# A change to a kernel

A Trainium2 kernel in Tile. Each change is traced through the code before it is run; then its result is given, and at the end why.

## The inputs

From the reference program:

~~~python
D_MODEL = 1024
BATCH = 1
SEQ = 512
DEPTH = 2
HEAD_DIM = 64
N_HEADS_A = D_MODEL // HEAD_DIM
WIDTH_A = N_HEADS_A * HEAD_DIM
N_Q_HEADS_B = D_MODEL // HEAD_DIM
N_KV_HEADS_B = 4
GROUP_B = N_Q_HEADS_B // N_KV_HEADS_B
WIDTH_B = N_Q_HEADS_B * HEAD_DIM
KV_WIDTH_B = N_KV_HEADS_B * HEAD_DIM
WINDOW = 128
Q_BLOCK = 128
ROT_DIM = HEAD_DIM // 4
ROPE_THETA = 500000.0
EPS = 1e-6
N_A_LAYERS = DEPTH // 2
N_B_LAYERS = DEPTH - N_A_LAYERS
DEPTH_2 = 1
D_MIX = D_MODEL
HG_HEADS = 4
HG_DK = 128
HG_DV = 128
HG_WIDTH = HG_HEADS * HG_DV
HG_CHUNK = 64
SA_HEADS = 4
SA_HEAD_DIM = 64
SA_WIDTH = SA_HEADS * SA_HEAD_DIM
IDX_HEADS = 8
IDX_DIM = 32
IDX_TOPK_MAX = 256
IDX_TOPK_DIV = 4
CV_WIDTH = D_MIX - HG_WIDTH - SA_WIDTH
CV_WIDTH_FILTER = 31
D_FF = 4 * D_MODEL
N_MOD = 6
NEG_BIG = -1e30
TINY = 1e-30
D_IN = sum(IN_SIZES)
_drawn_inputs = setup_inputs
def setup_inputs(seed=0):
    out = dict(first_inputs(seed))
    for name, value in second_inputs(seed + 1).items():
        if name != "x":
            out[name + "_2"] = value
    return out
def setup_inputs(seed=0):
    import zlib
    import numpy as np
    out = dict(_drawn_inputs(seed))
    spreads = {}
    factors = {'norm_a_g': 7.429,
     'b_forget': 4.405,
     'qnorm_a_g': 8.0,
     'knorm_a_g': 8.0,
     'kv_norm_g': 8.0,
     'knorm_b_g': 8.0,
     'norm_b_g': 8.0,
     'qnorm_b_g': 8.0,
     'sinks': 64.0,
     'norm_mix_w_2': 31.368,
     'hg_onorm_w_2': 64.0,
     'cv_b_2': 200.0,
     'cv_ln_w_2': 200.0,
     'cv_ln_b_2': 200.0,
     'ada_b_2': 7.212,
     'norm_mlp_w_2': 8.0,
     'cv_w_2': 12.502,
     'mlp_w1_2': 7.846,
     'mlp_w2_2': 7.245}
    for name, (base, spread) in spreads.items():
        noise = np.random.default_rng([zlib.crc32(name.encode()), seed]).standard_normal(out[name].shape)
        drawn = base * np.exp(spread * noise) if base else spread * noise
        out[name] = __import__('jax').numpy.asarray(drawn.astype(out[name].dtype))
    for name, factor in factors.items():
        out[name] = (out[name] * factor).astype(out[name].dtype)
    return out
~~~

## The kernel

This version passes the check below. Parts that the changes do not touch are left out, as marked.

~~~python
from contextlib import ExitStack
import numpy as np
import concourse.bass as bass
import concourse.tile as tile
from concourse import mybir
from concourse._compat import with_exitstack
F32 = mybir.dt.float32
F32R = mybir.dt.float32r
BF16 = mybir.dt.bfloat16
U8 = mybir.dt.uint8
I32 = mybir.dt.int32
AF = mybir.ActivationFunctionType
ALU = mybir.AluOpType
AX = mybir.AxisListType
PSUM = bass.MemoryType.PSUM
DRAM = bass.MemoryType.DRAM
EPS = 1e-6
BIG = 1e30
NEG_BIG = -1e30
TINY = 1e-30
MAGIC = 12582912.0
COLS = {}
# ... lines 23 to 27 left out
NCOLS = _n
ROWS = {}
# ... lines 30 to 34 left out
NROWS = _n
CONST = {}
# ... lines 37 to 40 left out
NCONST = _n
def _two_pi_parts():
    rest, parts = 2 * np.pi, []
    for _ in range(4):
        e = np.floor(np.log2(rest))
        c = np.floor(rest / 2.0 ** (e - 11)) * 2.0 ** (e - 11)
        parts.append(float(c))
        rest -= c
    return parts
@with_exitstack
def decoder_kernel(ctx: ExitStack, tc: tile.TileContext, a: dict, out: bass.AP, upto="all"):
    nc = tc.nc
    te, ve, ac, gp, sy = nc.tensor, nc.vector, nc.scalar, nc.gpsimd, nc.sync
    const = ctx.enter_context(tc.tile_pool(name="const", bufs=1))
    s8 = ctx.enter_context(tc.tile_pool(name="s8", bufs=12))
    wpool = ctx.enter_context(tc.tile_pool(name="wpool", bufs=1))
    work = ctx.enter_context(tc.tile_pool(name="work", bufs=1))
    small = ctx.enter_context(tc.tile_pool(name="small", bufs=1))
    psum = ctx.enter_context(tc.tile_pool(name="psum", bufs=1, space=PSUM))
    dram = ctx.enter_context(tc.tile_pool(name="dram", bufs=1, space=DRAM))
    def S8(shape, dt, name):
        return s8.tile(shape, dt, name=name, tag="s8")
    def W2(name, shape=(128, 512), dt=F32, tag="w2"):
        return work.tile(list(shape), dt, name=name, tag=tag, bufs={"w2": 7, "pt": 3}[tag])
    def S4(shape, name, dt=F32):
        return work.tile(list(shape), dt, name=name, tag="s4", bufs=7)
    def U4(name):
        return S4([128, 1024], name)
    def after(i, dep):
        tc.add_manual_dep(i.ins, dep.ins.name, mybir.DependencyInfo(mybir.DependencyClass.NoSync,
                          mybir.DependencyReason.DATA), reason="not before it is needed")
    def R4(name):
        return work.tile([128, 1024], F32, name=name, tag="r4", bufs=3)
    def SM(w, name):
        return small.tile([128, w], F32, name=name, tag=f"sm{w}", bufs=12 if w <= 8 else {16: 1, 24: 3, 32: 6}[w])
    def PM(name, shape=(128, 512), tag="mm"):
        return psum.tile(list(shape), F32, name=name, tag=tag, bufs={"mm": 3, "ss": 2, "tt": 2, "oo": 1}[tag])
    vlast = [None]
    def note(eng, i):
        if eng is ve:
            vlast[0] = i
        return i
    def ts(eng, o, i, s1, op0, s2=None, op1=None, **kw):
        if op1 is None:
            return note(eng, eng.tensor_scalar(o, i, s1, None, op0=op0, **kw))
        return note(eng, eng.tensor_scalar(o, i, s1, s2, op0=op0, op1=op1, **kw))
    def tt(eng, o, x, y, op):
        return note(eng, eng.tensor_tensor(o, x, y, op=op))
    def stt(o, x, s, y, op0, op1, **kw):
        return note(ve, ve.scalar_tensor_tensor(o, x, s, y, op0=op0, op1=op1, **kw))
    xs = [U4("xx") for _ in range(4)]
    sy.dma_start(xs[0], a["x"][0])
    ident = const.tile([128, 128], F32, name="ident")
    masks = W2("masks")[:, 0:384]
    causb = const.tile([128, 128], BF16, name="causb")
    bandb = const.tile([128, 256], BF16, name="bandb")
    cols = const.tile([128, NCOLS], F32, name="cols")
    sy.dma_start(ident, a["const"][:, 0:128])
    def col(name, j=0, n=1):
        o = COLS[name][0]
        return cols[:, o + j:o + j + n]
    def row_dma(dst, name, j=0, n=None, eng=None):
        o, w = ROWS[name]
        n = w if n is None else n
        src = a["rows"][0:1, o + j:o + j + n]
        return (eng or ac).dma_start(dst, src.to_broadcast([128, n]))
    nag = R4("nag")
    wq0 = [wpool.tile([128, 2, 512], F32, name="raw", tag="raw", bufs=3) for _ in range(3)]
# ... lines 109 to 114 left out
    sy.dma_start(cols, a["cols"])
    sy.dma_start(masks, a["const"][:, 128:512])
    rsm = const.tile([128, 88], F32, name="rsm")
    row_dma(rsm, "sink", 0, 88, eng=sy)
    pos_i = const.tile([128, 4], I32, name="pos_i")
    sy.dma_start(pos_i, a["pos"])
    def late_consts(dep):
        for c in ("qga", "qgb"):
            o = COLS[c][0]
            after(ts(ve, cols[:, o:o + 1], cols[:, o:o + 1], -0.125, ALU.mult), dep)
        after(ve.tensor_copy(identb, ident), dep)
        after(ve.tensor_copy(causb, masks[:, 0:128]), dep)
        after(ve.tensor_copy(bandb, masks[:, 128:384]), dep)
    identb = const.tile([128, 128], BF16, name="identb")
    mhalf = const.tile([128, 16], F32, name="mhalf")
    gp.memset(mhalf, -0.5)
    ones1 = const.tile([128, 1], F32, name="ones1")
    gp.memset(ones1, 1.0)
    warm = const.tile([128, 1], F32, name="warm")
    ac.activation(warm, ones1, AF.Square)
    qsc = const.tile([128, 1], F32, name="qsc")
    gp.memset(qsc, -0.125)
    def low_keys(name):
        t = S8([128, 4, 512], F32R, name)
        gp.memset(t[64:128, 0:4:2].bitcast(F32), 0.0)
        gp.memset(t[0:64, 1:4:2].bitcast(F32), 0.0)
        return t
    def rstd(ss, w, n, name, f=1.0):
        m = SM(w, name + "m")
        ts(ve, m, ss, f / n, ALU.mult, f * EPS, ALU.add)
        r = SM(w, name + "r")
        tt(gp, r, m, mhalf[:, 0:w], ALU.pow)
        return r
    ropes = {}
    def rope_tables():
        pf = SM(4, "pf")
        after(ve.tensor_copy(pf, pos_i), lastn)
        ang = SM(32, "ang")
        tt(ve, ang.rearrange("p (t j) -> p t j", j=8), pf[:, :, None].to_broadcast([128, 4, 8]),
           rsm[:, None, 80:88].to_broadcast([128, 4, 8]), ALU.mult)
        n = SM(32, "n")
        ts(ve, n, ang, 1.0 / (2 * np.pi), ALU.mult, MAGIC, ALU.add)
        ts(ve, n, n, MAGIC, ALU.subtract)
        nh = SM(32, "nh")
        ts(ve, nh, n, 1.0 / 2048, ALU.mult, MAGIC, ALU.add)
        ts(ve, nh, nh, MAGIC, ALU.subtract, 2048.0, ALU.mult)
        nl = SM(32, "nl")
        tt(ve, nl, n, nh, ALU.subtract)
        r = ang
        for c in _two_pi_parts():
            for part in (nh, nl):
                r2 = SM(32, "rr")
                stt(r2, part, -c, r, ALU.mult, ALU.add)
                r = r2
        lim = 3.1415925
        rs = SM(32, "rs")
        ts(ve, rs, r, lim, ALU.min, -lim, ALU.max)
        rc = SM(32, "rc")
        ts(ve, rc, r, float(np.pi / 2), ALU.add)
        m = SM(32, "mm_")
        ts(ve, m, rc, float(np.pi), ALU.is_gt)
        rc2 = SM(32, "rc2")
        stt(rc2, m, float(-2 * np.pi), rc, ALU.mult, ALU.add)
        rc3 = SM(32, "rc3")
        ts(ve, rc3, rc2, lim, ALU.min, -lim, ALU.max)
        sn = SM(32, "sn")
        ac.activation(sn, rs, AF.Sin)
        cs = SM(32, "cs")
        ac.activation(cs, rc3, AF.Sin)
        sn3 = sn.rearrange("p (t j) -> p t j", j=8)
        cs3 = cs.rearrange("p (t j) -> p t j", j=8)
        for w, nm in ((0, "q"), (1, "k")):
            g1 = rsm[:, None, 16 + 32 * w:24 + 32 * w].to_broadcast([128, 4, 8])
            g2 = rsm[:, None, 24 + 32 * w:32 + 32 * w].to_broadcast([128, 4, 8])
            tab = const.tile([128, 4, 2, 2, 8], F32, name="rope" + nm)
            tt(ve, tab[:, :, 0, 0], cs3, g1, ALU.mult)
            tt(ve, tab[:, :, 0, 1], sn3, g1, ALU.mult)
            tt(ve, tab[:, :, 1, 1], cs3, g2, ALU.mult)
            stt(tab[:, :, 1, 0], sn3, -1.0, g2, ALU.mult, ALU.mult)
            ropes[nm] = tab
    gpa = ()
    spare = {"on": False, "n": 0}
    def split_tiles(c):
        spare["n"] += 1
        if spare["on"] and c == 512 and spare["n"] % 5 == 0:
            t = S8([128, 4, 512], F32R, "whl")
            return t[:, 0:2], t[:, 2:4]
        return [wpool.tile([128, 2, c], F32R, name=n, tag=n, bufs=4) for n in ("wh", "wl")]
    def load_group(src, c=512, g=None, gpl=None, pre=(), deps=()):
        res = []
        for half in range(2):
            for q in range(2):
                if len(res) < len(pre):
                    r = pre[len(res)]
                else:
                    r = wpool.tile([128, 2, c], F32, name="raw", tag="raw", bufs=3)
# ... lines 211 to 223 left out
    def mm3(o, pairs):
        n = len(pairs)
        for i, ((lh, ll), (rh, rl)) in enumerate(pairs):
            te.matmul(o, lh, rh, start=i == 0, stop=False)
            te.matmul(o, lh, rl, start=False, stop=False)
            te.matmul(o, ll, rh, start=False, stop=i == n - 1)
    def gemm_t(xt, w, tb, o, ks=range(8), c0=0):
        xh, xl = xt
        n = o.shape[-1]
        mm3(o, [((xh[k // 4][:, k % 4, tb * 128:tb * 128 + 128], xl[k // 4][:, k % 4, tb * 128:tb * 128 + 128]),
                 (w[k // 2][0][:, k % 2, c0:c0 + n], w[k // 2][1][:, k % 2, c0:c0 + n])) for k in ks])
    def gemm_w(xt, w, c0, m, o, half=None):
        xh, xl = xt
        t = slice(0, 512) if half is None else slice(half * 256, half * 256 + 256)
        mm3(o, [((w[k // 2][0][:, k % 2, c0:c0 + m], w[k // 2][1][:, k % 2, c0:c0 + m]),
                 (xh[k // 4][:, k % 4, t], xl[k // 4][:, k % 4, t])) for k in range(8)])
    def new_xt(name):
        return ([S8([128, 4, 512], F32R, name + f"h{i}") for i in range(2)],
                [S8([128, 4, 512], F32R, name + f"l{i}") for i in range(2)])
    def split_ps(xh, xl, ps):
        return ac.activation(xh, ps, AF.Copy), tt(ve, xl, ps, xh.bitcast(F32), ALU.subtract)
    def to_xt(xt, u, tb, shift=None):
        t = slice(tb * 128, tb * 128 + 128)
        for q in range(2):
            pt = PM("pt", (128, 4, 128), "tt")
            xh, xl = xt[0][q][:, :, t], xt[1][q][:, :, t]
            for k in range(4):
                te.transpose(pt[:, k], u[:, (4 * q + k) * 128:(4 * q + k + 1) * 128], ident)
            if shift is None:
                i = split_ps(xh, xl, pt)
            else:
                for k in range(4):
                    c = shift[:, 4 * q + k:4 * q + k + 1]
                    ac.activation(xh[:, k], pt[:, k], AF.Identity, bias=c)
                    i = stt(xl[:, k], pt[:, k], c, xh[:, k].bitcast(F32), ALU.add, ALU.subtract)
        return i
    last = {}
    def norm_r(h, u, name):
        ss = SM(1, name + "s")
        last["sq"] = ac.activation(u, h, AF.Square, accum_out=ss)
        return rstd(ss, 1, 1024, name)
    mod = const.tile([128, 48], F32, name="mod")
    ada = {"j": 0, "c": None}
    ADEP = int("1")
    def ada_step(n=1):
        if ada["j"] < 48 and ada["c"] is None:
            crow = U4("crow")
            row_dma(crow, "c")
            cact = R4("cact")
            ac.activation(cact, crow, AF.Tanh, scale=0.5)
            stt(cact, cact, 1.0, crow, ALU.add, ALU.mult)
            ts(ve, cact, cact, 0.5, ALU.mult)
            ada["c"] = cact
        for j in range(ada["j"], min(48, ada["j"] + n)):
            w = R4("adaw")
            sy.dma_start(w, a["ada"][j])
            i = ve.tensor_tensor_reduce(w, w, ada["c"], 1.0, 0.0, op0=ALU.mult, op1=ALU.add, accum_out=mod[:, j:j + 1])
            if ADEP and vlast[0] is not None:
                after(i, vlast[0])
            ada["j"] = j + 1
    hd = {}
    for nm in ("a", "b", "c"):
        hd[nm] = dram.tile([128, 4, 1024], F32, name="hd" + nm)
    cd = dram.tile([16, 512], F32, name="cd")
    xta = new_xt("xa")
    for tb in range(4):
# ... lines 290 to 292 left out
        if tb > 0:
            after(last["sq"], sp[0])
        lastn = stt(u, xx, r, nag, ALU.mult, ALU.mult)
        sp = to_xt(xta, u, tb)
        if tb == 0:
            wq0 = load_group(a["wa"][0], pre=wq0, deps=((last["sq"], lastn), (last["sq"], lastn), sp, sp))
            late_consts(lastn)
    pending = []
    KD = "g"
    def flush(keep=0):
        for g in list(pending):
            if next(g, None) is None:
                pending.remove(g)
        while len(pending) > keep:
            for g in list(pending):
                if next(g, None) is None:
                    pending.remove(g)
    def headnorm(ps, nh, name):
        sq = W2("sq")
        ac.activation(sq[:, :nh * 64], ps, AF.Square)
        ss = SM(8, name + "s")
        ve.tensor_reduce(ss[:, :nh], sq[:, :nh * 64].rearrange("p (h d) -> p h d", d=64), axis=AX.X, op=ALU.add)
        m = SM(8, name + "m")
        ts(ve, m[:, :nh], ss[:, :nh], 1.0 / 64, ALU.mult, EPS, ALU.add)
        r = SM(8, name + "r")
        tt(gp, r[:, :nh], m[:, :nh], mhalf[:, :nh], ALU.pow)
        def scaled():
            res = []
            for q in range(nh // 4):
                t = W2("qd", (128, 4, 64))
                tt(ve, t, ps[:, q * 256:q * 256 + 256].rearrange("p (h d) -> p h d", d=64),
                   r[:, 4 * q:4 * q + 4, None].to_broadcast([128, 4, 64]), ALU.mult)
                res.append(t)
            return res
        return scaled
    def rope(q4, tab):
        U = W2("ropeu", (128, 4, 2, 8))
        V = W2("ropev", (128, 4, 2, 8))
        for x0, t, o in ((0, 0, U), (8, 1, V)):
            tt(gp, o, q4[:, :, None, x0:x0 + 8].to_broadcast([128, 4, 2, 8]),
               tab[:, None, t].to_broadcast([128, 4, 2, 8]), ALU.mult)
        tt(gp, q4[:, :, 0:16], U.rearrange("p h a b -> p h (a b)"), V.rearrange("p h a b -> p h (a b)"), ALU.add)
    def forget():
        wr = W2("wfr", (128, 8, 16))
        ac.dma_start(wr, a["wf"])
        wh = W2("wfh", (128, 8, 16), F32R)
        ac.activation(wh, wr, AF.Copy)
        wl = W2("wfl", (128, 8, 16), F32R)
        tt(ve, wl, wr, wh.bitcast(F32), ALU.subtract)
        ps = PM("psf")
# ... lines 343 to 345 left out
        pt = PM("ptz", (128, 64), "tt")
        for tb in range(4):
# ... lines 348 to 352 left out
        ac.activation(u, u, AF.Exp, scale=-1.0)
# ... lines 354 to 363 left out
        pt = PM("ptf", (128, 512), "tt")
        for tb in range(4):
# ... lines 366 to 384 left out
    def pair_t(ts_, parts, tb):
        pt = PM("pt", (128, 4, 128), "tt")
        for q, t in enumerate(ts_):
            for p in range(2):
                te.transpose(pt[:, 2 * q + p], t[:, 2 * p:2 * p + 2].rearrange("p a b -> p (a b)"), ident)
        for q, (g, hi, lo) in enumerate(parts):
            stack(pt[:, 2 * q:2 * q + 2], g, hi, lo, tb)
    def qk_group(xt, w, parts, tab=None, off=None):
        n = 4 * len(parts)
        for tb in range(4):
# ... lines 395 to 400 left out
            def finish(tb=tb, scaled=scaled):
                qd = scaled()
                for t in qd:
                    if tab is not None:
                        rope(t, tab[:, tb])
                yield 1
                pair_t(qd, parts, tb)
                yield None
            pending.append(finish())
            yield
    def qk_mm(o, q, kh, kl, qs, ks, stop):
        te.matmul(o, q[:, qs], kh[:, ks], start=True, stop=False)
        te.matmul(o, q[:, qs], kl[:, ks], start=False, stop=stop)
    def pair_qk(Q, KH, KL, pl):
        def qk(S, s, i, stop):
            n, h = max(256, 128 * (i + 1)), 2 * pl + s
            qk_mm(S[:, :n], Q[:, h], KH[:, h], KL[:, h], slice(i * 128, i * 128 + 128), slice(0, n), stop)
        return qk
    def run(g):
        for _ in g:
            pass
    def v_group(xt, w, dst, c=512):
        for tb in range(4):
            ps = PM("psv")
            gemm_t(xt, w, tb, ps[:, :c])
            flush(2)
            ac.activation(dst[:, tb], ps[:, :c], AF.Copy)
            yield
    def prob(S, pos_row, n, init, nm, l, name):
        Sp = W2("Sp")
        ve.tensor_tensor_reduce(Sp[:, :n], S, pos_row, 1.0, init, op0=ALU.add, op1=ALU.min, accum_out=nm)
        P = W2("P")
        ac.activation(P[:, :n], Sp[:, :n], AF.Exp, bias=nm, scale=-1.0, accum_out=l)
        return P
    def normalise(P, l):
        rl = SM(1, "rl")
        ve.reciprocal(rl, l)
        gp.tensor_scalar(P, P, rl, 1.0, op0=ALU.mult, op1=ALU.mult)
    cnt = [0, int("5")]
    def evac(o, i):
        cnt[0] += 1
        if cnt[0] % cnt[1]:
            ac.activation(o, i, AF.Copy)
        else:
            ve.tensor_copy(o, i)
    def fox_pair(qk, v, p, pos_of, O):
        for i in range(4):
            n = 128 * (i + 1)
            PT = []
            for s in range(2):
                S = PM("S", tag="ss")
                pos_row, tri = pos_of(s, i)
                qk(S, s, i, not tri)
                if tri:
                    te.matmul(S[:, n - 128:n], identb, causb, start=False, stop=True)
                nm, l = SM(1, "nm"), SM(1, "l")
                P = prob(S[:, :n], pos_row, n, 3e38, nm, l, "fx")
                normalise(P[:, :n], l)
                pt = PM("ptp", (128, 4, 128), "tt")
                for j in range(i + 1):
                    te.transpose(pt[:, j], P[:, j * 128:(j + 1) * 128], ident)
                T = W2("PT", (128, 4, 128), tag="pt")
                evac(T[:, :i + 1], pt[:, :i + 1])
                PT.append(T)
            for j in range(i + 1):
                for s in range(2):
                    te.matmul(O[64 * s:64 * s + 64, i * 128:(i + 1) * 128],
                              v[:, j, (2 * p + s) * 64:(2 * p + s + 1) * 64], PT[s][:, j],
                              start=j == 0, stop=j == i)
            yield
    def gate_unit(xt, w, c0):
        ps = PM("psg")
        gemm_w(xt, w, c0, 128, ps)
        t = W2("tg")
        ac.activation(t, ps, AF.Tanh, scale=0.5)
        y = W2("yg")
        return y, ve.scalar_tensor_tensor(y, t, 1.0, ps, op0=ALU.add, op1=ALU.mult)
    def finish_og(xt, k, o_ap, y):
        og = W2("og")
        stt(og, o_ap, 0.5, y, ALU.mult, ALU.mult)
        xh, xl = xt[0][k // 4][:, k % 4], xt[1][k // 4][:, k % 4]
        gp.tensor_scalar(xh, og, 1.0, 0.0, op0=ALU.mult, op1=ALU.add)
        tt(ve, xl, og, xh.bitcast(F32), ALU.subtract)
    xto = ([None, None], [None, None])
    osb = {}
    def gates(xt, wsrc, half, og, o_of, g=None):
        wg = load_group(wsrc, g=g)
        og[0][half] = S8([128, 4, 512], F32R, "ogh")
        og[1][half] = S8([128, 4, 512], F32R, "ogl")
        for m in range(4):
            y, last = gate_unit(xt, wg, 128 * m)
            finish_og(og, 4 * half + m, o_of(m), y)
        return last
    qkt, vt = {}, {}
    def a_qk(r):
        Q, KH = S8([128, 4, 512], F32R, "Q"), S8([128, 4, 512], F32R, "KH")
        KL = low_keys("KL")
        qkt[r] = Q, KH, KL
        yield from qk_group(xta, wq0 if r == 0 else load_group(a["wa"][r]), ((col("qga"), Q, None), (col("kga"), KH, KL)))
    def a_v(half):
        vt[half] = S8([128, 4, 512], F32, "v")
        yield from v_group(xta, load_group(a["wa"][4 + half]), vt[half])
    def a_fox(p):
        r, pl, half = p // 2, p % 2, p // 4
        Q, KH, KL = qkt[r]
        ck = S4([128, 2, 512], "ck")
        for s in range(2):
            ac.dma_start(ck[:, s], cd[2 * p + s:2 * p + s + 1, :].to_broadcast([128, 512]))
        O = PM("O", tag="oo")
        yield from fox_pair(pair_qk(Q, KH, KL, pl), vt[half], p % 4, lambda s, i: (ck[:, s, :128 * (i + 1)], True), O)
        if pl == 0:
            osb[p // 2] = S4([128, 2, 512], "osb")
        ac.activation(osb[p // 2][:, pl], O, AF.Copy)
        yield
    G = {}
    for w in "q0 q0 q0 q0 v0 v0 R F v0 v0 p0 p0 p0 p0 p0 q1 q1 d2 q1 q1 p1 q2 d2 q2 d2 p1 p1 q2 q2 v1 p1 p2 p2 p2 p2 p3 v1 p3 p3 d2 p1 p3 d2 d2 v1 v1 d2 p4 q3 p2 q3 p3 d2 q3 p4 p4 q3 p4 p5 d2 p5 d2 p5 p5 p4 p6 p6 p6 p6 g0 p6 p7 p7 p7 p7 p5 p7 d2 g1 d2".split():
        n = int(w[1]) if len(w) > 1 else 0
        if w == "F":
            flush()
            forget()
        elif w == "R":
            flush()
# ... lines 523 to 525 left out
        elif w[0] == "p":
            if w not in G:
                flush()
                G[w] = a_fox(n)
            next(G[w], None)
        elif w[0] == "g":
            flush()
            lastg = gates(xta, a["wa"][6 + n], n, xto, lambda m, n=n: osb[2 * n + m // 2][:, m % 2])
        else:
            g = G.get(w[:2]) or G.setdefault(w[:2], (a_qk if w[0] == "q" else a_v)(n))
            for _ in range(4 if len(w) == 3 and w[2] == "*" else 1 if len(w) == 2 else int(w[2])):
                next(g, None)
    def residual(xt, wname, src, dst, late, gcast=None, then=None, ks=range(8), gpl=()):
        hs = [S8([128, 2, 1024], F32, "hres") for _ in range(2)]
        for i in range(2):
            for j in range(2):
# ... lines 542 to 559 left out
    def after_a(tb, h):
        if upto == "A":
            sy.dma_start(out[tb], h)
            return
        u = U4("ub")
        r = norm_r(h, u, "nb")
        ts(ve, u, h, r, ALU.mult)
        to_xt(xtb, u, tb)
# ... lines 568 to 573 left out
    vb = S8([128, 4, 512], F32, "vb")[:, :, 0:256]
    nsink = const.tile([128, 16], F32, name="nsink")
# ... lines 576 to 578 left out
    OT, Qm = {}, {}
    cnt[1] = int("1000")
    def b_kv(_):
        yield from qk_group(xtb, load_group(a["wkv"], g=col("kvg", 0, 8)), ((col("kgb"), KHb, KLb),), ropes["k"], vb)
    def b_q(m):
        Qm[m] = [S8([128, 4, 512], F32R, "Qb") for _ in range(2)]
        yield from qk_group(xtb, load_group(a["wb"][m], g=nbg), tuple((col("qgb"), q, None) for q in Qm[m]),
                            ropes["q"])
    def b_attn(m, n):
        Qs = Qm[m]
        if (m, 0) not in OT:
            for i in range(2):
                OT[m, i] = S4([128, 2, 512], "OT")
        k0, nk = (0, 128) if n == 0 else ((n - 1) * 128, 256)
        nm, l = SM(8, "nm8"), SM(8, "l8")
        Ps = [S4([128, 4, 256], "Pb") for _ in range(2)]
        for s in range(2):
            for i2 in range(2):
                S = PM("S", (128, 2, 256), tag="ss")
                for ii in range(2):
                    i = 2 * i2 + ii
                    qk_mm(S[:, ii], Qs[i // 2][:, 2 * (i % 2) + s], KHb[:, 2 * m + s], KLb[:, 2 * m + s],
                          slice(n * 128, n * 128 + 128), slice(k0, k0 + 256), True)
                for ii in range(2):
                    i = 2 * i2 + ii
                    j = s * 4 + i
                    Sp = W2("Spb")
                    ve.tensor_tensor_reduce(Sp[:, :nk], S[:, ii, :nk], bandb[:, 256 - nk:256], 1.0,
                                            nsink[:, m * 8 + j:m * 8 + j + 1], op0=ALU.add, op1=ALU.min,
                                            accum_out=nm[:, j:j + 1])
                    ac.activation(Ps[s][:, i, :nk], Sp[:, :nk], AF.Exp, bias=nm[:, j:j + 1], scale=-1.0,
                                  accum_out=l[:, j:j + 1])
            yield
        e = SM(8, "e8")
        tt(ve, e, nm, rsm[:, m * 8:m * 8 + 8], ALU.add)
        ac.activation(e, e, AF.Exp)
        rl = SM(8, "rl8")
        tt(ve, rl, l, e, ALU.add)
        ve.reciprocal(rl, rl)
        O = PM("Ob", (128, 4, 128), tag="oo")
        nkb = nk // 128
        PTs = {}
        for s in range(2):
            for i in range(4):
                j = s * 4 + i
                gp.tensor_scalar(Ps[s][:, i, :nk], Ps[s][:, i, :nk], rl[:, j:j + 1], 1.0, op0=ALU.mult, op1=ALU.mult)
            for kb in range(nkb):
                pt = PM("ptp", (128, 4, 128), "tt")
                for i in range(4):
                    te.transpose(pt[:, i], Ps[s][:, i, kb * 128:kb * 128 + 128], ident)
                T = W2("PT", (128, 4, 128), tag="pt")
                evac(T, pt)
                PTs[s, kb] = T
            yield
        for kb in range(nkb):
            for s in range(2):
                g = 2 * m + s
                te.matmul(O[64 * s:64 * s + 64], vb[:, n - nkb + 1 + kb, g * 64:g * 64 + 64],
                          PTs[s, kb], start=kb == 0, stop=kb == nkb - 1)
        for i in range(2):
            evac(OT[m, i][:, :, n * 128:(n + 1) * 128], O[:, 2 * i:2 * i + 2])
        yield
    G = {}
    for w in "k0 k0 k0 k0 q0 q0 q0 x01 x01 x01 q0 q1 d2 x01 x01 x02 x03 x02 x03 x03 x03 x03 x02 x00 q1 d2 x02 x00 d2 q1 d2 x02 d2 q1 x00 x11 x10 x11 d2 x00 x00 g0 x11 x13 x11 x13 x12 x11 x12 d2 x12 x12 x10 x13 x12 d2 x13 x10 x10 x13 x10 g1".split():
        n = int(w[1])
        if w[0] == "d":
            ada_step(n)
        elif w[0] == "x":
            if w not in G:
                flush()
                G[w] = b_attn(n, int(w[2]))
            next(G[w], None)
        elif w[0] == "g":
            flush()
            lastg = gates(xtb, a["wb"][2 + n], n, xto, lambda i, n=n: OT[n, i // 2][:, i % 2], g=nbg)
        else:
            g = G.get(w[:2]) or G.setdefault(w[:2], (b_q if w[0] == "q" else b_kv)(n))
            for _ in range(4 if len(w) == 3 and w[2] == "*" else 1 if len(w) == 2 else int(w[2])):
                next(g, None)
    ada_step(max(0, int("40") - ada["j"]))
    ada["c"] = None
    def mod_col(part):
        c = mod[:, part * 8:part * 8 + 8]
        tt(ve, c, c, col("adab", part * 8, 8), ALU.add)
        return c
# ... lines 664 to 682 left out
    def after_b(tb, h):
        if upto == "B":
            sy.dma_start(out[tb], h)
            return
        u = U4("uc")
        r = norm_r(h, u, "nc")
        stt(u, h, r, A1, ALU.mult, ALU.mult)
        to_xt(xtc, u, tb, sh1)
# ... lines 691 to 695 left out
    idc = const.tile([128, 64], F32, name="idc")
    tt(ve, idc, ident[:, 0:64], ident[:, 64:128], ALU.add)
    levm = const.tile([128, 6, 64], U8, name="levm")
# ... lines 699 to 702 left out
    LAG = "v"
    SELP = "p"
    RPO = "v"
    bigc = const.tile([128, 1], F32, name="bigc")
# ... lines 707 to 709 left out
    pos_m = {}
    def score(tb):
        n = 128 * (tb + 1)
        sct = work.tile([128, 2, 512], F32, name="sct", tag="r4", bufs=3)
        sc, cur = sct[:, 0], sct[:, 1]
        for h in range(8):
            S = PM("Si", tag="ss")
            te.matmul(S[:, :n], qst[tb][0:96, h], kst[0:96, 0:tb + 1].rearrange("p a b -> p (a b)"),
                      start=True, stop=True)
            rs = W2("rsi")
            ac.activation(rs[:, :n], S[:, :n], AF.Relu, scale=float(32 ** -0.5))
            wcol = siw[:, tb, h:h + 1]
            if h == 0:
                ts(ve, sc[:, :n], rs[:, :n], wcol, ALU.mult)
            else:
                stt(sc[:, :n], rs[:, :n], wcol, sc[:, :n], ALU.mult, ALU.add)
        gp.affine_select(sc[:, n - 128:n], sc[:, n - 128:n], pattern=[[-1, 128]], compare_op=ALU.is_ge,
                         fill=NEG_BIG, base=0, channel_multiplier=1)
        return sct
# ... lines 729 to 763 left out
    lb = const.tile([128, 4], F32, name="lb")
    tt(ve, lb, lbt, lbt, ALU.subtract)
    oml = const.tile([128, 4], F32, name="oml")
    ts(ve, oml, lb, -1.0, ALU.mult, 1.0, ALU.add)
    xtm = ([None, None], [None, None])
    def mix_out(q, k, o, f=1.0):
        for part in xtm:
            if part[q] is None:
                part[q] = S8([128, 4, 512], F32R, "xm")
        xh, xl = xtm[0][q][:, k], xtm[1][q][:, k]
        last["m"] = ac.activation(xh, o, AF.Copy, scale=f)
        if f == 1.0:
            tt(ve, xl, o, xh.bitcast(F32), ALU.subtract)
        else:
            stt(xl, o, f, xh.bitcast(F32), ALU.mult, ALU.subtract)
    def hg_gates(hh):
# ... lines 780 to 785 left out
        for j in range(2):
# ... lines 787 to 789 left out
            E = W2("E")
# ... lines 791 to 812 left out
        yield
    def hg_values(hh, kG, qv, last):
        gg = S4([128, 4, 256], "gg")
        onr = W2("onr", (128, 256))
# ... lines 817 to 819 left out
        for tb in range(4):
# ... lines 821 to 831 left out
    def hg_head(h, kG, qv, gv, gg):
# ... lines 833 to 835 left out
        of = SM(24, "of")
# ... lines 837 to 849 left out
        AT = W2("AT", (128, 4, 128), tag="pt")
        gp.memset(AT[64:128, :, 0:64], 0.0)
        D = W2("D", (128, 4, 64))
        OFF = S4([128, 6, 128], "OFF")
        def blocks(x, y):
            ps = PM("psA", (128, 4, 64), "ss")
            for c in range(4):
                for s in range(2):
                    t = slice(c * 128 + s * 64, c * 128 + s * 64 + 64)
                    te.matmul(ps[64 * s:64 * s + 64, c], x[:, t], y[:, t], start=True, stop=True)
            return ps
        tt(ve, D, blocks(k, q), idc[:, None, :].to_broadcast([128, 4, 64]), ALU.mult)
        for lev in range(9):
# ... lines 863 to 867 left out
            X = W2("X")
# ... lines 869 to 892 left out
            elif lev == 7:
                for c in range(2):
                    te.matmul(ps[:, c], X[:, 256 * c:256 * c + 128], X[:, 256 * c + 128:256 * c + 256],
                              start=True, stop=True)
                ac.activation(OFF[:, 0:2], ps[:, 0:2], AF.Copy)
            else:
                for c in range(2):
                    te.matmul(ps[:, 2 * c:2 * c + 2], X[:, 128 * c:128 * c + 128], X[:, 256:512],
                              start=True, stop=True)
                ac.activation(OFF[:, 2:6], ps, AF.Copy)
        for s in range(2):
            r = slice(64 * s, 64 * s + 64)
            ac.activation(AT[r, :, r], D[r], AF.Copy)
        yield
        off = {(0, 1): 0, (2, 3): 1, (0, 2): 2, (0, 3): 3, (1, 2): 4, (1, 3): 5}
        O = PM("Oh", (128, 4, 128), tag="oo")
        for i in range(4):
            for j in range(i + 1):
                te.matmul(O[:, i], AT[:, i] if i == j else OFF[:, off[j, i]], gv[:, j, jj * 128:(jj + 1) * 128],
                          start=j == 0, stop=j == i)
        on = W2("on", (128, 4, 128))
        tt(ve, on, O, gg[:, :, jj * 128:(jj + 1) * 128], ALU.mult)
        sq = W2("sq")
        ss = SM(4, "hs")
        for tb in range(4):
            ac.activation(sq[:, tb * 128:tb * 128 + 128], O[:, tb], AF.Square, accum_out=ss[:, tb:tb + 1])
        r = rstd(ss, 4, 128, "hh", 4.0)
        for tb in range(4):
            ac.activation(on[:, tb], on[:, tb], AF.Copy, scale=r[:, tb:tb + 1])
        pt = PM("pth", (128, 4, 128), "tt")
        for tb in range(4):
            te.transpose(pt[:, tb], on[:, tb], ident)
        mix_out(0, h, pt.rearrange("p a b -> p (a b)"))
        yield
    siw = const.tile([128, 4, 8], F32, name="siw")
    svw = qst = kst = glu = sqk = cv = None
    def u_sv():
        nonlocal svw
        wv = load_group(a["w2v"], 264, gpl=gpc)
        svw = S4([128, 4, 256], "svw")
        for tb in range(4):
            ps = PM("psv2")
            gemm_t(xtc, wv, tb, ps[:, :264])
            ac.activation(svw[:, tb], ps[:, :256], AF.Copy)
            ts(ve, siw[:, tb], ps[:, 256:264], float(8 ** -0.5), ALU.mult)
    def u_iq():
        nonlocal qst, kst
# ... lines 940 to 943 left out
        for tb in range(4):
# ... lines 945 to 963 left out
    def u_cu():
# ... lines 965 to 968 left out
        for m in (2, 3, 0, 1):
            ps = PM("psc")
            gemm_w(xtc, wc, 128 * m, 128, ps)
            if m >= 2:
                t = W2("tc")
                ac.activation(t, ps, AF.Tanh, scale=0.5)
                psa.append(t)
            else:
                stt(glu[:, m], psa[m], 1.0, ps, ALU.add, ALU.mult)
    def u_sqk():
        nonlocal sqk
        wqk = load_group(a["w2"][0], gpl=gpc)
        sqk = S8([128, 4, 512], F32R, "Qs"), S8([128, 4, 512], F32R, "KHs"), low_keys("KLs")
        for tb in range(4):
            ps = PM("psqk")
            gemm_t(xtc, wqk, tb, ps)
            t = W2("qd", (128, 2, 4, 64))
            ac.activation(t, ps.rearrange("p (q h d) -> p q h d", q=2, d=64), AF.Copy)
            pair_t((t[:, 0], t[:, 1]), ((qsc, sqk[0], None), (ones1, sqk[1], sqk[2])), tb)
            if tb % 2:
                yield
    def u_dsa(ps):
        for p in ps:
            O = PM("Od", tag="oo")
            yield from fox_pair(pair_qk(*sqk, p), svw, p, lambda s, i: (causb, False) if i == 0 else (pos_m[i], False), O)
            mix_out(1, p, O)
            yield
    def u_cv(ms=(0, 1)):
        nonlocal cv
        if cv is None:
            cv = S4([128, 2, 512], "cv")
        for m in ms:
            w0 = COLS["cvw"][0] + 31 * m
            ts(ve, cv[:, m], glu[:, m], cols[:, w0 + 30:w0 + 31], ALU.mult)
            for j in range(30):
                d = 30 - j
                stt(cv[:, m, d:512], glu[:, m, 0:512 - d], cols[:, w0 + j:w0 + j + 1], cv[:, m, d:512], ALU.mult, ALU.add)
            ac.activation(cv[:, m], cv[:, m], AF.Identity, bias=col("cvb", m), scale=0.5)
    def u_ln():
        ct = S4([128, 4, 256], "ct")
        for q in range(2):
            pt = PM("ptc", (128, 2, 2, 128), "tt")
            for t2 in range(2):
                for m in range(2):
                    tb = 2 * q + t2
                    te.transpose(pt[:, t2, m], cv[:, m, tb * 128:(tb + 1) * 128], ident)
            for t2 in range(2):
                tb = 2 * q + t2
                st = SM(6, "bst")
                x = pt[:, t2].rearrange("p a b -> p (a b)")
                ve.bn_stats(st, x)
                mv = SM(2, "bmv")
                ve.bn_aggr(mv, st)
                vr = SM(1, "vr")
                ts(ve, vr, mv[:, 1:2], EPS, ALU.add)
                rr = SM(1, "rrc")
                tt(gp, rr, vr, mhalf[:, 0:1], ALU.pow)
                ts(ve, ct[:, tb], x, mv[:, 0:1], ALU.subtract, rr, ALU.mult)
        for m in range(2):
            pt = PM("ptd", (128, 4, 128), "tt")
            for tb in range(4):
                te.transpose(pt[:, tb], ct[:, tb, m * 128:(m + 1) * 128], ident)
            zz = W2("zz")
            ac.activation(zz, pt.rearrange("p a b -> p (a b)"), AF.Identity, bias=col("lnb", m), scale=col("lnw", m))
            th = W2("th")
            ac.activation(th, zz, AF.Tanh, scale=0.5)
            stt(zz, th, 1.0, zz, ALU.add, ALU.mult)
            mix_out(1, 2 + m, zz, 0.5)
    ORDER = "iq sv s2 s3 f0 f0 f0 s1 v0 v0 t2 f1 f1 f1 cu h1 h1 t3 h0 h1 h0 c1 sqk h1 h0 t1 sqk h0 v1 d1 d1 d1 d1 d1 d0 v1 d0 d0 d0 c0 h2 h2 h2 ln h3 d0 h3 h3 h2 h3".split()
    gens = {}
    def unit(w):
        k, n = w[0], int(w[1]) if w[1].isdigit() else None
        if w == "sqk":
            return u_sqk()
        if k == "f":
            return hg_gates(n)
        if k == "v":
            return hg_values(n, *st["f", n])
        if k == "d":
            return u_dsa((n,))
        return hg_head(n, *st["v", n // 2])
    for w in ORDER:
        k, n = w[0], int(w[1]) if w[1].isdigit() else None
        if w in ("cu", "iq", "sv", "ln"):
            {"cu": u_cu, "iq": u_iq, "sv": u_sv, "ln": u_ln}[w]()
        elif w == "sqk" or k in "fvhd":
            if w not in gens:
                gens[w] = unit(w)
            next(gens[w])
        elif k == "s":
            st["s", n] = score(n)
        elif k == "t":
            select(n, st["s", n])
        else:
            u_cv((n,))
    g1 = mod_row(2, "g1")
    A2 = mod_row(4, "A2", "nmlp")
    sh2 = mod_col(3)
    xtf = new_xt("xf")
    def after_c(tb, h):
        if upto == "C":
            sy.dma_start(out[tb], h)
            return
        u = U4("ud")
        r = norm_r(h, u, "nd")
        stt(u, h, r, A2, ALU.mult, ALU.mult)
        to_xt(xtf, u, tb, sh2)
    residual(xtm, "wo2", lambda tb: hd["b"][:, tb], hd["c"], last["m"], gcast=g1, then=after_c, ks=[int(x) for x in "45671023"], gpl=gpo)
    if upto == "C":
        return
    spare["on"] = True
    acc = [S8([128, 2, 1024], F32, "acc") for _ in range(2)]
    ssf = SM(16, "ssf").rearrange("p (t j) -> p t j", j=4)
    gp.memset(ssf, 0.0)
    hs = None
    for g in range(4):
# ... lines 1085 to 1118 left out
        for cg in range(2):
            w = load_group(a["w2m"][2 * g + cg])
            for tb in range(4):
# ... lines 1122 to 1124 left out
                if g < 3:
                    gemm_t(act, w, tb, ps)
                    if g == 0:
                        ac.activation(av, ps, AF.Copy)
                    else:
                        tt(ve, av, ps, av, ALU.add)
                    if g == 2:
                        tt(gp, av, av, g2[:, c], ALU.mult)
                        tt(gp, hs[tb][:, c], hs[tb][:, c], av, ALU.add)
                    continue
                parts = ((0, 512),) if (cg, tb) != (1, 3) else ((0, 256), (256, 256))
                for c0, n in parts:
                    if c0:
                        ps = PM("psw")
                    gemm_t(act, w, tb, ps[:, 0:n], c0=c0)
                    t = W2("gm2")
                    c = slice(cg * 512 + c0, cg * 512 + c0 + n)
                    tt(ve, t[:, 0:n], ps[:, 0:n], g2[:, c], ALU.mult)
                    tt(ve, hs[tb][:, c], t[:, 0:n], hs[tb][:, c], ALU.add)
                    sq = W2("sqn")
                    j = 2 * cg + (c0 > 0)
                    ac.activation(sq[:, 0:n], hs[tb][:, c], AF.Square, accum_out=ssf[:, tb, j:j + 1])
                o = acc[tb // 2][:, tb % 2]
                if cg == 0:
                    tt(gp, o[:, 0:512], hs[tb][:, 0:512], fin[:, 0:512], ALU.mult)
                else:
                    ss = SM(1, "nfs")
                    ve.tensor_reduce(ss, ssf[:, tb], axis=AX.X, op=ALU.add)
                    r = rstd(ss, 1, 1024, "nf")
                    stt(o[:, 512:], hs[tb][:, 512:], r, fin[:, 512:], ALU.mult, ALU.mult)
                    sy.dma_start(out[tb][:, 512:], o[:, 512:])
                    ac.activation(o[:, 0:512], o[:, 0:512], AF.Copy, scale=r)
                    ac.dma_start(out[tb][:, 0:512], o[:, 0:512])
def _tform(w, c=512):
    w = w.reshape(8, 128, -1, c)
    return w.transpose(2, 1, 0, 3)
def _pc(v):
    return v.reshape(-1, 128).T
def _layout(i):
    f = np.float32
    A = {}
# ... lines 1166 to 1168 left out
    q, k, v, fl, gt = wa[:, 0:1024], wa[:, 1024:2048], wa[:, 2048:3072], wa[:, 3072:3088], wa[:, 3088:4112]
    qk = [np.concatenate([q[:, 256 * r:256 * r + 256], k[:, 256 * r:256 * r + 256]], axis=1) for r in range(4)]
    A["wa"] = np.concatenate([_tform(t) for t in (*qk, v, gt)])
    A["wf"] = _tform(fl, 16)[0]
    A["woa"] = _tform(i["w_out_a"][0])
# ... lines 1174 to 1181 left out
    hq, hf, hi, hg, sq, sk, sv, iq, ik, iw, cu = (w[:, o[n]:o[n + 1]] for n in range(11))
# ... lines 1183 to 1191 left out
    def put(name, v, rows=slice(None)):
        c, n = COLS[name]
        cols[rows, c:c + n] = v
    two = lambda g: np.tile(g.reshape(64), 2)[:, None]
# ... lines 1196 to 1200 left out
    for nm, g in (("qgb", i["qnorm_b_g"].reshape(64)), ("kgb", i["knorm_b_g"].reshape(64))):
# ... lines 1202 to 1210 left out
    def rput(name, v):
        c, n = ROWS[name]
        rows[0, c:c + n] = v.reshape(-1)
# ... lines 1214 to 1237 left out
def kernel(**inputs):
    import concourse.bacc as bacc
    from concourse.bass_utils import run_bass_kernel_spmd
    arrays = _layout({n: np.asarray(v) for n, v in inputs.items()})
    nc = bacc.Bacc("TRN2", target_bir_lowering=False, num_devices=1)
    aps = {n: nc.dram_tensor(f"in_{n}", v.shape, mybir.dt.from_np(v.dtype), kind="ExternalInput").ap()
           for n, v in arrays.items()}
    out = nc.dram_tensor("out_0", (4, 128, 1024), F32, kind="ExternalOutput").ap()
    with tile.TileContext(nc) as tc:
        decoder_kernel(tc, aps, out)
    r = run_bass_kernel_spmd(nc, [{f"in_{n}": v for n, v in arrays.items()}], core_ids=[0])
    return r.results[0]["out_0"].reshape(1, 512, 1024)
~~~

## The check

Each version is built for the chip and then run in the instruction-level simulator with its race detector on. The run must end, and the outputs must be finite and agree with the reference within bounds. A version can fail by a data race, a semaphore race, a deadlock, NaN or inf, wrong values, a read of memory that it has not written, or a refusal by the build. The simulator fills memory that was never written with NaN and refuses most reads of bytes that still belong to an earlier tile. Tile gives a tile its slot at its first write; tiles of one tag take their slots in the order in which the code first writes them, while other ready work may be reordered; a deadlock over slots is found when the kernel is built.

## Change 1, to the kernel above

~~~diff
--- before.py
+++ after.py
@@ -126,8 +126,6 @@
         after(ve.tensor_copy(causb, masks[:, 0:128]), dep)
         after(ve.tensor_copy(bandb, masks[:, 128:384]), dep)
     identb = const.tile([128, 128], BF16, name="identb")
-    mhalf = const.tile([128, 16], F32, name="mhalf")
-    gp.memset(mhalf, -0.5)
     ones1 = const.tile([128, 1], F32, name="ones1")
     gp.memset(ones1, 1.0)
     warm = const.tile([128, 1], F32, name="warm")
@@ -139,11 +137,9 @@
         gp.memset(t[64:128, 0:4:2].bitcast(F32), 0.0)
         gp.memset(t[0:64, 1:4:2].bitcast(F32), 0.0)
         return t
-    def rstd(ss, w, n, name, f=1.0):
-        m = SM(w, name + "m")
-        ts(ve, m, ss, f / n, ALU.mult, f * EPS, ALU.add)
+    def rstd(ms, w, name, eps=EPS):
         r = SM(w, name + "r")
-        tt(gp, r, m, mhalf[:, 0:w], ALU.pow)
+        ts(ve, r, ms, eps, ALU.add, -0.5, ALU.pow)
         return r
     ropes = {}
     def rope_tables():
@@ -260,8 +256,8 @@
     last = {}
     def norm_r(h, u, name):
         ss = SM(1, name + "s")
-        last["sq"] = ac.activation(u, h, AF.Square, accum_out=ss)
-        return rstd(ss, 1, 1024, name)
+        last["sq"] = ac.activation(u, h, AF.Square, scale=1.0 / 32, accum_out=ss)
+        return rstd(ss, 1, name)
     mod = const.tile([128, 48], F32, name="mod")
     ada = {"j": 0, "c": None}
     ADEP = int("1")
@@ -309,13 +305,10 @@
                     pending.remove(g)
     def headnorm(ps, nh, name):
         sq = W2("sq")
-        ac.activation(sq[:, :nh * 64], ps, AF.Square)
+        ac.activation(sq[:, :nh * 64], ps, AF.Square, scale=0.125)
         ss = SM(8, name + "s")
         ve.tensor_reduce(ss[:, :nh], sq[:, :nh * 64].rearrange("p (h d) -> p h d", d=64), axis=AX.X, op=ALU.add)
-        m = SM(8, name + "m")
-        ts(ve, m[:, :nh], ss[:, :nh], 1.0 / 64, ALU.mult, EPS, ALU.add)
-        r = SM(8, name + "r")
-        tt(gp, r[:, :nh], m[:, :nh], mhalf[:, :nh], ALU.pow)
+        r = rstd(ss[:, :nh], nh, name)
         def scaled():
             res = []
             for q in range(nh // 4):
@@ -432,10 +425,6 @@
         P = W2("P")
         ac.activation(P[:, :n], Sp[:, :n], AF.Exp, bias=nm, scale=-1.0, accum_out=l)
         return P
-    def normalise(P, l):
-        rl = SM(1, "rl")
-        ve.reciprocal(rl, l)
-        gp.tensor_scalar(P, P, rl, 1.0, op0=ALU.mult, op1=ALU.mult)
     cnt = [0, int("5")]
     def evac(o, i):
         cnt[0] += 1
@@ -443,7 +432,16 @@
             ac.activation(o, i, AF.Copy)
         else:
             ve.tensor_copy(o, i)
-    def fox_pair(qk, v, p, pos_of, O):
+    def to_channels(O, rl, name):
+        on = W2(name, (128, 4, 2, 64))
+        tt(ve, on, O, rl[:, :, :, None].to_broadcast([128, 4, 2, 64]), ALU.mult)
+        pt = PM("pto", (128, 4, 128), "tt")
+        for i in range(4):
+            te.transpose(pt[:, i], on[:, i].rearrange("p a b -> p (a b)"), ident)
+        return pt
+    def fox_pair(qk, v, p, pos_of):
+        O = PM("O", (128, 4, 2, 64), tag="oo")
+        l = SM(8, "l8f")
         for i in range(4):
             n = 128 * (i + 1)
             PT = []
@@ -453,21 +451,21 @@
                 qk(S, s, i, not tri)
                 if tri:
                     te.matmul(S[:, n - 128:n], identb, causb, start=False, stop=True)
-                nm, l = SM(1, "nm"), SM(1, "l")
-                P = prob(S[:, :n], pos_row, n, 3e38, nm, l, "fx")
-                normalise(P[:, :n], l)
+                P = prob(S[:, :n], pos_row, n, 3e38, SM(1, "nm"), l[:, 2 * i + s:2 * i + s + 1], "fx")
                 pt = PM("ptp", (128, 4, 128), "tt")
                 for j in range(i + 1):
                     te.transpose(pt[:, j], P[:, j * 128:(j + 1) * 128], ident)
                 T = W2("PT", (128, 4, 128), tag="pt")
                 evac(T[:, :i + 1], pt[:, :i + 1])
                 PT.append(T)
-            for j in range(i + 1):
-                for s in range(2):
-                    te.matmul(O[64 * s:64 * s + 64, i * 128:(i + 1) * 128],
-                              v[:, j, (2 * p + s) * 64:(2 * p + s + 1) * 64], PT[s][:, j],
+            for s in range(2):
+                for j in range(i + 1):
+                    te.matmul(O[:, i, s], PT[s][:, j], v[:, j, (2 * p + s) * 64:(2 * p + s + 1) * 64],
                               start=j == 0, stop=j == i)
             yield
+        rl = SM(8, "rl8f")
+        ve.reciprocal(rl, l)
+        return to_channels(O, rl.rearrange("p (i s) -> p i s", s=2), "onf")
     def gate_unit(xt, w, c0):
         ps = PM("psg")
         gemm_w(xt, w, c0, 128, ps)
@@ -506,11 +504,10 @@
         ck = S4([128, 2, 512], "ck")
         for s in range(2):
             ac.dma_start(ck[:, s], cd[2 * p + s:2 * p + s + 1, :].to_broadcast([128, 512]))
-        O = PM("O", tag="oo")
-        yield from fox_pair(pair_qk(Q, KH, KL, pl), vt[half], p % 4, lambda s, i: (ck[:, s, :128 * (i + 1)], True), O)
+        pt = yield from fox_pair(pair_qk(Q, KH, KL, pl), vt[half], p % 4, lambda s, i: (ck[:, s, :128 * (i + 1)], True))
         if pl == 0:
             osb[p // 2] = S4([128, 2, 512], "osb")
-        ac.activation(osb[p // 2][:, pl], O, AF.Copy)
+        ac.activation(osb[p // 2][:, pl], pt.rearrange("p a b -> p (a b)"), AF.Copy)
         yield
     G = {}
     for w in "q0 q0 q0 q0 v0 v0 R F v0 v0 p0 p0 p0 p0 p0 q1 q1 d2 q1 q1 p1 q2 d2 q2 d2 p1 p1 q2 q2 v1 p1 p2 p2 p2 p2 p3 v1 p3 p3 d2 p1 p3 d2 d2 v1 v1 d2 p4 q3 p2 q3 p3 d2 q3 p4 p4 q3 p4 p5 d2 p5 d2 p5 p5 p4 p6 p6 p6 p6 g0 p6 p7 p7 p7 p7 p5 p7 d2 g1 d2".split():
@@ -615,13 +612,10 @@
         rl = SM(8, "rl8")
         tt(ve, rl, l, e, ALU.add)
         ve.reciprocal(rl, rl)
-        O = PM("Ob", (128, 4, 128), tag="oo")
+        O = PM("Ob", (128, 4, 2, 64), tag="oo")
         nkb = nk // 128
         PTs = {}
         for s in range(2):
-            for i in range(4):
-                j = s * 4 + i
-                gp.tensor_scalar(Ps[s][:, i, :nk], Ps[s][:, i, :nk], rl[:, j:j + 1], 1.0, op0=ALU.mult, op1=ALU.mult)
             for kb in range(nkb):
                 pt = PM("ptp", (128, 4, 128), "tt")
                 for i in range(4):
@@ -630,13 +624,15 @@
                 evac(T, pt)
                 PTs[s, kb] = T
             yield
-        for kb in range(nkb):
-            for s in range(2):
-                g = 2 * m + s
-                te.matmul(O[64 * s:64 * s + 64], vb[:, n - nkb + 1 + kb, g * 64:g * 64 + 64],
-                          PTs[s, kb], start=kb == 0, stop=kb == nkb - 1)
+        for s in range(2):
+            g = 2 * m + s
+            for i in range(4):
+                for kb in range(nkb):
+                    te.matmul(O[:, i, s], PTs[s, kb][:, i], vb[:, n - nkb + 1 + kb, g * 64:g * 64 + 64],
+                              start=kb == 0, stop=kb == nkb - 1)
+        pt = to_channels(O, rl.rearrange("p (s i) -> p i s", s=2), "onb")
         for i in range(2):
-            evac(OT[m, i][:, :, n * 128:(n + 1) * 128], O[:, 2 * i:2 * i + 2])
+            evac(OT[m, i][:, :, n * 128:(n + 1) * 128], pt[:, 2 * i:2 * i + 2])
         yield
     G = {}
     for w in "k0 k0 k0 k0 q0 q0 q0 x01 x01 x01 q0 q1 d2 x01 x01 x02 x03 x02 x03 x03 x03 x03 x02 x00 q1 d2 x02 x00 d2 q1 d2 x02 d2 q1 x00 x11 x10 x11 d2 x00 x00 g0 x11 x13 x11 x13 x12 x11 x12 d2 x12 x12 x10 x13 x12 d2 x13 x10 x10 x13 x10 g1".split():
@@ -916,7 +912,8 @@
         ss = SM(4, "hs")
         for tb in range(4):
             ac.activation(sq[:, tb * 128:tb * 128 + 128], O[:, tb], AF.Square, accum_out=ss[:, tb:tb + 1])
-        r = rstd(ss, 4, 128, "hh", 4.0)
+        ts(ve, ss, ss, 1.0 / 32, ALU.mult)
+        r = rstd(ss, 4, "hh", 4 * EPS)
         for tb in range(4):
             ac.activation(on[:, tb], on[:, tb], AF.Copy, scale=r[:, tb:tb + 1])
         pt = PM("pth", (128, 4, 128), "tt")
@@ -989,9 +986,9 @@
                 yield
     def u_dsa(ps):
         for p in ps:
-            O = PM("Od", tag="oo")
-            yield from fox_pair(pair_qk(*sqk, p), svw, p, lambda s, i: (causb, False) if i == 0 else (pos_m[i], False), O)
-            mix_out(1, p, O)
+            pt = yield from fox_pair(pair_qk(*sqk, p), svw, p,
+                                     lambda s, i: (causb, False) if i == 0 else (pos_m[i], False))
+            mix_out(1, p, pt.rearrange("p a b -> p (a b)"))
             yield
     def u_cv(ms=(0, 1)):
         nonlocal cv
@@ -1019,10 +1016,7 @@
                 ve.bn_stats(st, x)
                 mv = SM(2, "bmv")
                 ve.bn_aggr(mv, st)
-                vr = SM(1, "vr")
-                ts(ve, vr, mv[:, 1:2], EPS, ALU.add)
-                rr = SM(1, "rrc")
-                tt(gp, rr, vr, mhalf[:, 0:1], ALU.pow)
+                rr = rstd(mv[:, 1:2], 1, "rrc")
                 ts(ve, ct[:, tb], x, mv[:, 0:1], ALU.subtract, rr, ALU.mult)
         for m in range(2):
             pt = PM("ptd", (128, 4, 128), "tt")
@@ -1143,14 +1137,14 @@
                     tt(ve, hs[tb][:, c], t[:, 0:n], hs[tb][:, c], ALU.add)
                     sq = W2("sqn")
                     j = 2 * cg + (c0 > 0)
-                    ac.activation(sq[:, 0:n], hs[tb][:, c], AF.Square, accum_out=ssf[:, tb, j:j + 1])
+                    ac.activation(sq[:, 0:n], hs[tb][:, c], AF.Square, scale=1.0 / 32, accum_out=ssf[:, tb, j:j + 1])
                 o = acc[tb // 2][:, tb % 2]
                 if cg == 0:
                     tt(gp, o[:, 0:512], hs[tb][:, 0:512], fin[:, 0:512], ALU.mult)
                 else:
                     ss = SM(1, "nfs")
                     ve.tensor_reduce(ss, ssf[:, tb], axis=AX.X, op=ALU.add)
-                    r = rstd(ss, 1, 1024, "nf")
+                    r = rstd(ss, 1, "nf")
                     stt(o[:, 512:], hs[tb][:, 512:], r, fin[:, 512:], ALU.mult, ALU.mult)
                     sy.dma_start(out[tb][:, 512:], o[:, 512:])
                     ac.activation(o[:, 0:512], o[:, 0:512], AF.Copy, scale=r)
~~~

### Trace

1. The diff in its order.
 - `mhalf` and its memset go. `rstd` becomes one VectorE `tensor_scalar` (add, pow) into an SM tile.
 - `norm_r`, `headnorm`, `hg_head`, `u_ln` and the final norm: the mean factor moves into the Square's scale (1/32, 0.125) or a `ts` by 1/32.
 - `normalise` goes. `to_channels` is added: one W2 tile (tag `w2`, 7 slots), one PM tile `pto` (tag `tt`, 2 slots), four transposes.
 - `fox_pair` makes its own O `(128,4,2,64)` (tag `oo`, 1 slot) and `l8f`, `rl8f` (tag `sm8`). Its matmul operands swap, the loop becomes s outer and j inner, and it ends with `to_channels`.
 - `a_fox` and `u_dsa` take `pt` as the return value.
 - `b_attn`: the scaling of Ps goes, its matmuls become s, i, kb, then `to_channels`.

2. Does `rstd` keep its numbers? Square with scale 1/32 gives x²/1024, so the sum is the mean over 1024. With 0.125 it is x²/64, summed over 64. In `hg_head`, the old f = 4, n = 128 gives ss/32 + 4·EPS; the new code multiplies by 1/32 and adds `4 * EPS`. The final norm sums `ssf` of scaled squares. All match. The operand is fp32 in SBUF and both scalars are immediates, a plain VectorE form. Every printed use of `mhalf` is removed. Closed for the printed lines.

3. Are the head widths right? In `headnorm`, `rstd(ss[:, :nh], nh, name)` returns a tile of width nh, read as `r[:, 4*q:4*q+4]` for q < nh/4: columns 0..3 and 4..7 when nh = 8. Inside bounds.

4. Do the accumulation groups in O clear one another? O is 4·2·64 = 512 fp32, one 2 KiB bank. The Trainium skill's PSUM page says a first matmul clears the bits of the whole bank on the quadrants it writes, so two open groups there would break. At i = 3, s = 0 the j loop runs 0,1,2,3 with start at 0 and stop at 3, and only then does s = 1 start. Finished groups lose bits but not data. In `b_attn` kb is innermost, so (s, i) groups also close one at a time. No wrong sums here.

5. Are layout and divisor right? `te.matmul(O[:, i, s], PT[s][:, j], v...)` contracts keys and leaves queries on partitions, 64 channels free. `l[:, 2*i+s]` matches the rearrange `(i s)`; in `b_attn`, j = s*4+i matches `(s i)`. The transpose of `on[:, i]` puts s·64+d on partitions, as the old output slices `64*s` did. `to_channels` reads one PSUM tensor (O) and one SBUF tensor (`rl`), within VectorE's single PSUM input. Each column of `l` is written by an Exp before the reciprocal. Closed.

6. Do the `b_attn` PT tiles fit 3 slots? With nkb = 2, four are made in the order (0,0), (0,1), (1,0), (1,1). The fourth waits for (0,0), which the s = 0 matmuls read along with (0,1) only. Those do not need the fourth. Closed within one unit. In its order string x02 stands at two steps while x03 runs all five, so x03's O is created, used and read within its own last step before x02's. Closed.

7. The same question for `fox_pair`, whose O is first written in its first step. There are four yields, one per i; `to_channels` and the copy to `osb` come with the fifth `next`. The order string has p0 five times in a row: fine. Then p1 appears, then twice, then once after `v1`: four steps. Next come `p2 p2 p2 p2 p3 v1 p3 p3 d2 p1`. The fifth step of p1 is therefore traced after all four blocks of p2 and three blocks of p3.

8. Who frees the only `oo` slot? p2's first matmul into its O needs p1's O released. In the old code p1's last reader was `ac.activation(osb[...], O, AF.Copy)`, writing the `osb` tile that p0 had already made. That copy needed no new slot in `w2` or `tt`, so as ready work it could move ahead. In the new code p1's O is read by `tt(ve, on, O, ...)`, where `on` is a new `w2` tile. Tiles of one tag are first written in code order, so that `on` must follow the Sp and P tiles of p2 and of p3's first three blocks.

9. Can p2's tiles move on while p2's O is unwritten? Its tiles of the tags `w2`, `tt` and `pt` in order are, per (i, s): Sp, P (`w2`), `ptp` (`tt`, 2 slots), PT (`pt`, 3 slots). PT is released only after the matmuls into O read it.
 - (0,0), (0,1), (1,0): three PTs fill all three `pt` slots at best. None can be read, because matmuls into O of p2 have no slot.
 - (1,1): its `ptp` is transposed and holds a `tt` slot, since its `evac` has no PT slot.
 - (2,0): its `ptp` takes the second `tt` slot and stops likewise.
 - (2,1): its `ptp` has no `tt` slot, so P of (2,1) is never released.
 - (3,0), (3,1) and p3's blocks: their P tiles pile up in `w2`, nothing transposes them. p2 leaves three P tiles, and p3's first three blocks would add six: nine against 7 slots.

10. Does `on` of p1 get its slot? It follows those nine unreleased P tiles in `w2` order, and only seven slots exist. So `on` is never written and p1's O is never released. Could p3's own blocks drain it? No: they need `ptp` slots behind p2's (2,1). Could VectorE or ACT reordering help? No, because the order of first writes inside `w2` is fixed. The cycle is: O of p2 → release of O of p1 → `on` of p1 → P tiles of p2 and p3 → `ptp` slots → PT slots → matmuls into O of p2.

11. Might another instruction release one of those slots? `flush` runs pending `finish` generators, which add further `w2` and `tt` tiles in the same order and free none of these. The unseen `qk_group` lines cannot release p2's PTs, whose only readers are the printed O matmuls. p2 itself repeats the shape: its fifth step comes after four p3 steps and one p4 step.

12. `u_dsa` with `d1 d1 d1 d1 d1 d0` completes five steps of d1 before d0, so that stage would be safe. The norm edits and the group order are sound.

13. Weighing: arithmetic, layout, PSUM bits and operand legality close. The one fault is the slot cycle from p1's late fifth step, and it does not depend on timing. It would be met when the build allocates slots, before any value exists. The forecast is a deadlock.

Verdict before the run: it deadlocks (chance of passing: 4 in 100).

### Result

The version deadlocked.

~~~text
DeadlockException: Deadlock detected!
Tile of_8371 (needed by I-8372, InstMemset from kernel.py::833) is waiting for a slot of tag 'sm24' of pool 'small' (bufs=3); all of that tag's slots are held by of_6969, of_7151, of_8151.
Tile KL_1928 (needed by I-1929, InstMemset from kernel.py::137) is waiting for a slot of tag 's8' of pool 's8' (bufs=12); all of that tag's slots are held by KH_1100, KH_826, KL_1101, KL_827, Q_1099, Q_825, v_1374, v_393, xah0_115, xah1_116, xal0_117, xal1_118.
Tile O_1502 (needed by I-1530, InstMatmult from kernel.py::463) is waiting for a slot of tag 'oo' of pool 'psum' (bufs=1); all of that tag's slots are held by O_1069.
Tile PT_1558 (needed by I-1559, InstTensorCopy from kernel.py::434) is waiting for a slot of tag 'pt' of pool 'work' (bufs=3); all of that tag's slots are held by PT_1515, PT_1528, PT_1544.
Tile ptp_1588 (needed by I-1589, InstMatmult from kernel.py::457) is waiting for a slot of tag 'tt' of pool 'psum' (bufs=2); all of that tag's slots are held by ptp_1555, ptp_1573.
Tile P_1720 (needed by I-1721, InstActivation from kernel.py::426) is waiting for a slot of tag 'w2' of pool 'work' (bufs=7); all of that tag's slots are held by P_1586, P_1607, P_1623, P_1652, P_1665, P_1706, Sp_1718.
Tile adaw_1829 (needed by I-1830, InstDMACopy from kernel.py::275) is waiting for a slot of tag 'r4' of pool 'work' (bufs=3); all of that tag's slots are held by adaw_1823, adaw_1826, cact_922.
Tile S_1783 (needed by I-1784, InstMatmult from kernel.py::405) is waiting for a slot of tag 'ss' of pool 'psum' (bufs=2); all of that tag's slots are held by S_1731, S_1746.
Tile wh_2597 (needed by I-2599, InstActivation from kernel.py::210) is waiting for a slot of tag 'wh' (without tag= or offset=, a tile's tag is its name) of pool 'wpool' (bufs=4); all of that tag's slots are held by wh_1933, wh_1939, wh_1945, wh_1951.
[cut]
~~~

## Trying a fix

Steps 7 to 10 found it: `O_1502` waits for `O_1069`, `PT_1558` and `ptp_1588` queue behind it, and `P_1720` finds all seven `w2` slots held, six by P tiles, one by `Sp_1718`. The late `to_channels` also trails in `d0`, which step 12 passed over.

~~~diff
--- before.py
+++ after.py
@@ -463,5 +463,6 @@
                     te.matmul(O[:, i, s], PT[s][:, j], v[:, j, (2 * p + s) * 64:(2 * p + s + 1) * 64],
                               start=j == 0, stop=j == i)
-            yield
+            if i < 3:
+                yield
         rl = SM(8, "rl8f")
         ve.reciprocal(rl, l)
@@ -1049,5 +1050,5 @@
             if w not in gens:
                 gens[w] = unit(w)
-            next(gens[w])
+            next(gens[w], None)
         elif k == "s":
             st["s", n] = score(n)
~~~

Every p unit takes four steps before the next one starts, so `on`, its transposes and the last copy now precede the next O in each tag's order. The fifth step becomes empty, hence the default in `next`. Each `osb` tile is made earlier, but four of them with two `ck` tiles fit seven `s4` slots. `b_attn` still frees its first PTs in time. Left-out slot demand and numerical bounds are the remaining risks. Chance of passing: 78 in 100.

The patched version was refused by the build.

~~~text
DOES NOT COMPILE: (TensorScalarPtr: I-123)Source Kernel "kernel:"File "kernel.py",line 86 [INTERNAL_ERROR] [NCC_IXCG864] ISA check failed
 6# 0x0000555CEA61859B in bin/walrus_driver
[cut]
~~~

### A second try, on top of the first

The run shows the first fault gone: slots are now allocated, and the build goes on to a second fault that the deadlock hid. The message is cut, but names `I-123`, a `TensorScalarPtr` from line 86, which by count is the two-operation `tensor_scalar` in `ts`. The old `rstd` passed through that line on VectorE with mult and add. Change 1 sends add and pow there, from `norm_r` first, so the pow is the likely refusal. The old code ran every pow on GpSimd as a `tensor_tensor` with `mhalf`, and that built. A repair can supply that form. Since `norm_r`, `headnorm`, `hg_head`, `u_ln` and the final norm all call `rstd`, restoring it there, with `mhalf`, mends them all and keeps the folded mean factors.

~~~diff
--- before.py
+++ after.py
@@ -127,4 +127,6 @@
         after(ve.tensor_copy(bandb, masks[:, 128:384]), dep)
     identb = const.tile([128, 128], BF16, name="identb")
+    mhalf = const.tile([128, 16], F32, name="mhalf")
+    gp.memset(mhalf, -0.5)
     ones1 = const.tile([128, 1], F32, name="ones1")
     gp.memset(ones1, 1.0)
@@ -139,6 +141,8 @@
         return t
     def rstd(ms, w, name, eps=EPS):
+        m = SM(w, name + "m")
+        ts(ve, m, ms, eps, ALU.add)
         r = SM(w, name + "r")
-        ts(ve, r, ms, eps, ALU.add, -0.5, ALU.pow)
+        tt(gp, r, m, mhalf[:, 0:w], ALU.pow)
         return r
     ropes = {}
~~~

Both forms stood in the passing kernel: `u_ln` added EPS on VectorE, and GpSimd raised to `mhalf`. `mhalf` takes 64 bytes per partition, as before, and is wide enough for w up to 8. Each m tile is read at once, so twelve slots per small tag suffice. The open risks are the late normalisation, not yet run in the simulator, and a further refusal behind the cut message. Chance of passing: 84 in 100.

The patched version passed the check.

The check confirms values and order for the two patches together. The early `to_channels` cures the ring, and pow on GpSimd removes the refusal; which operation was refused was inferred, and `norm_r` as its first caller rests on left-out lines. No run tested a hunk alone, nor was the patched version run on a chip. It gives up the one-instruction `rstd` and a separate turn for `to_channels`. `b_attn` keeps its late call safely: its O is first written in that turn.

## Why change 1 failed

The deciding rule for the deadlock is the stated one that tiles of one tag are first written in code order. Before the change, p1's late step copied O into an `osb` tile p0 had already made, so O's release needed no new slot.

The second fault is a form that the build's ISA check refuses, most likely a VectorE `tensor_scalar` of add then pow. The old lines paired mult and add there and raised to `mhalf` in a GpSimd `tensor_tensor`.

On a chip. The build stops while the instructions are being ordered, so no program exists and nothing reaches a chip.

The trace in hindsight. The forecast was right, by the true cause of that stop. Steps 7 to 10 decided it. The trace missed a second fault, which the deadlock hid.

Step 2 is false in calling the add and pow `tensor_scalar` "a plain VectorE form": the build refused a two-operation `tensor_scalar`, and the patched version passed once pow was back on GpSimd. So step 12's "The norm edits and the group order are sound" fails for the norm edits, and step 13's "operand legality close" and "The one fault" fail too.

Step 6 is false in "x02 stands at two steps while x03 runs all five": x03's first turn comes when x02 has had one, and x02's second follows it. Its "x03's O is created, used and read within its own last step" is also false: `PM("Ob", ...)` is called in the third turn, and only the first write is in the fifth. Neither changes its closure.

Step 10's "nine unreleased P tiles" are those that code order puts before `on`; at the stop, six P tiles and one Sp tile fill the seven slots.

Step 1 is wrong to list `u_ln` among the norms whose mean factor moves: it has none, and what moves into `rstd` is its EPS add and its pow. This does not touch the verdict.

Step 12's "that stage would be safe" looks at d1's turns only: d0's fifth turn comes after three h2 turns, `ln` and one h3 turn, so the claim leans on left-out `hg_head` lines, since `Oh` also uses `oo`. In the patched version d0's work ends in its fourth turn, before h2 starts.

To carry over. When a change makes an accumulator's release pass through a new tile of a shared tag, find the turn at which that tile is traced and count the tiles of the same tag, from interleaved generators, that come before it and cannot be released until the accumulator's slot is free: if they can fill the tag's slots, the new tile is never written. Then check each instruction form the change newly uses against forms that already build: a deadlock can hide a refusal.
